# A change to a kernel

A Trainium2 kernel in raw Bass. Each change is traced through the code before it is run; then its result is given, and at the end why.

## The inputs

From the reference program:

~~~python
D_MODEL = 1024
BATCH = 1
SEQ = 256
DEPTH = 1
DEC_BATCH = 8
DEC_SEQ = 8
PAST_LEN = 2048
PAGE_SIZE = 128
SSD_INNER = 2 * D_MODEL
SSD_HEAD_DIM = 64
SSD_HEADS = SSD_INNER // SSD_HEAD_DIM
SSD_STATE = 128
SSD_GROUPS = 4
SSD_HPG = SSD_HEADS // SSD_GROUPS
CONV_K = 4
CONV_DIM = SSD_INNER + 2 * SSD_GROUPS * SSD_STATE
SSD_CHUNK = 128
GLA_HEADS = 4
GLA_KEY_DIM = D_MODEL // 2
GLA_VAL_DIM = D_MODEL
GLA_DK = GLA_KEY_DIM // GLA_HEADS
GLA_DV = GLA_VAL_DIM // GLA_HEADS
GLA_GATE_RANK = 16
GLA_TAU = 16.0
GLA_CHUNK = 64
N_EXPERTS = 16
N_EXPERT_GROUPS = 4
EXPERTS_PER_GROUP = N_EXPERTS // N_EXPERT_GROUPS
TOP_K = 2
EXPERT_FF = D_MODEL // 2
EPS = 1e-6
IN_SIZES = (SSD_INNER, CONV_DIM, SSD_HEADS, GLA_KEY_DIM, GLA_KEY_DIM, GLA_VAL_DIM, GLA_VAL_DIM,
            GLA_GATE_RANK, D_MODEL, D_MODEL)
IN_DIM = sum(IN_SIZES)
IN_OFFSETS = tuple(int(o) for o in np.cumsum(IN_SIZES)[:-1])
kernel_name = "hybrid_ssd_gla_moe_adaln_step"
~~~

The reference program's inputs, by name, type and shape:

~~~text
x_prompt: float32 [1, 256, 1024]
x_sample: float32 [8, 8, 1024]
c_prompt: float32 [1, 1024]
c_sample: float32 [8, 1024]
state_conv: float32 [1, 8, 3, 3072]
state_ssm: float32 [1, 8, 32, 64, 128]
state_gla: float32 [1, 8, 4, 128, 256]
w_ada: float32 [1, 1024, 6144]
b_ada: float32 [1, 6144]
norm1_w: float32 [1, 1024]
w_in: float32 [1, 1024, 10288]
conv_w: float32 [1, 4, 3072]
conv_b: float32 [1, 3072]
dt_bias: float32 [1, 32]
a_log: float32 [1, 32]
d_skip: float32 [1, 32]
ssd_norm_w: float32 [1, 2048]
w_ssd_br: float32 [1, 2048, 1024]
gla_gate_up: float32 [1, 16, 512]
gla_gate_b: float32 [1, 512]
gla_norm_w: float32 [1, 256]
w_gla_br: float32 [1, 1024, 1024]
merge_b: float32 [1, 2048]
w_out: float32 [1, 1024, 1024]
norm2_w: float32 [1, 1024]
w_router: float32 [1024, 16]
router_bias: float32 [16]
w_exp_gate: float32 [1, 16, 1024, 512]
w_exp_up: float32 [1, 16, 1024, 512]
w_exp_down: float32 [1, 16, 512, 1024]
final_norm_w: float32 [1024]
~~~

## The kernel

This version passes the check below. Parts that the changes do not touch are left out, as marked.

~~~python
from contextlib import ExitStack
import numpy as np
import concourse.bass as bass
from concourse import mybir
ALU = mybir.AluOpType
ACT = mybir.ActivationFunctionType
AX = mybir.AxisListType
F32 = mybir.dt.float32
U8 = mybir.dt.uint8
P = 128
D = 1024
KT = D // P
NP_, NS, ST = 256, 8, 8
NSAMP = NS * ST
T = NP_ + NSAMP
NSEQ = 1 + NS
HEADS, HD, NSTATE, GROUPS = 32, 64, 128, 4
PAIRS = HEADS // 2
PPG = PAIRS // GROUPS
GH, GDK, GDV = 4, 128, 256
RANK = 16
CONVK = 4
NX, NBC = 16, 8
# ... lines 24 to 30 stand in the diff
NEG = -3.0e38
LEVELS = [1, 256, 128, 64, 32, 16, 8, 4, 2]
NL = len(LEVELS)
MASKED = LEVELS[2:]
EXTW = CONVK - 1 + NP_ + NS * (CONVK - 1 + ST)
S0 = CONVK - 1 + NP_
SW = CONVK - 1 + ST
V_ADA, V_N1, V_N2, V_FIN, V_CB, V_SSDN, V_MRG = 0, 48, 56, 64, 72, 96, 112
# ... lines 39 to 45 stand in the diff
    def w_in(col, tiles):
        return [("in", col + 256 * i) for i in range(tiles // 2)]
    out = [("ada", c) for c in range(8)]
    out += w_in(W_Q, 4) + w_in(W_K, 4) + w_in(W_V, 8)
    p2 = w_in(W_R, 8) + w_in(W_B, 4) + w_in(W_C, 4) + w_in(W_X, 16)
    for i, c in enumerate(p2):
# ... lines 52 to 65 left out
C_SSD = C_GLA + 4
C_OUT = C_SSD + 8
C_MOE = C_OUT + 4
# ... lines 69 to 74 stand in the diff
    with ctx:
        def sb(name, shape, dt=F32):
            return ctx.enter_context(nc.sbuf_tensor(name, shape, dt))
        def sem(name):
            return ctx.enter_context(nc.semaphore(name))
        ring = sb("ring", [P, R, CH])
        cst = sb("cst", [P, NC])
# ... lines 82 to 84 left out
        hF = sb("hF", [P, KT, T])
        regA = sb("regA", [P, 5632])
# ... lines 87 to 90 left out
        oF = sb("oF", [P, KT, T])
        rF = sb("rF", [P, KT, T])
        bcF = sb("bcF", [P, NBC, T])
        xsF = sb("xsF", [P, NX, T])
# ... lines 95 to 107 left out
        G = sb("G", [P, 9900])
# ... lines 109 to 111 left out
            def take(self, *dims, part=P):
                n = int(np.prod(dims))
                a = self.region[0:part, self.at:self.at + n]
                self.at += n
                assert self.at <= self.width, (self.at, self.width)
                if len(dims) == 2:
                    a = a.rearrange("p (a b) -> p a b", a=dims[0])
                if len(dims) == 3:
                    a = a.rearrange("p (a b c) -> p a b c", a=dims[0], b=dims[1])
                return a
# ... lines 122 to 164 left out
        moe = Carve(G, 9900)
        gbF = moe.take(KT, T)
        rs4 = moe.take(GROUPS, T)
        sgt = moe.take(4, T)
        actF = moe.take(2, 4, T)
        combF = moe.take(T)
        scr = moe.take(3, E)
        bi = moe.take(12, 4)
        pair = moe.take(12, 6)
        gsc = moe.take(3, 4)
        geq = moe.take(3, 4)
        gone = moe.take(3, 4)
        mx = moe.take(3, 1)
        mx2 = moe.take(3, 1)
        mb = moe.take(3, E)
# ... lines 180 to 190 stand in the diff
        def ps(name):
            return ctx.enter_context(nc.psum_tensor(name, [P, 512], F32))
        pj = [ps("pjA"), ps("pjB")]
        b = [ps(f"bank{i}") for i in range(6)]
        ident = cst[:, C_ID:C_ID + P]
        upper = cst[:, C_U:C_U + P]
        after = cst[:, C_R:C_R + P]
        ones = cst[:, C_ONE:C_ONE + P]
        cmask = cst[:, C_CM:C_CM + T]
        dmask = cst[:, C_DM:C_DM + T]
        reset = cst[:, C_RS:C_RS + T]
        upper_s = cst[0:NSAMP, C_US:C_US + NSAMP]
        after_s = cst[0:NSAMP, C_RSS:C_RSS + NSAMP]
# ... lines 204 to 209 stand in the diff
        s_ready = [sem(f"s_ready{i}") for i in range(R)]
        s_ld0 = sem("s_ld0")
        s_ld1 = sem("s_ld1")
# ... lines 213 to 297 left out
        s_rtv = sem("s_rtv")
        s_ctr = sem("s_ctr")
        s_ctc = sem("s_ctc")
        s_cbb = sem("s_cbb")
        s_cbx = sem("s_cbx")
        s_sg = sem("s_sg")
        s_au = sem("s_au")
        s_ac = sem("s_ac")
# ... lines 306 to 312 stand in the diff
            def __init__(self, eng, s, at=0):
                self.eng, self.s, self.n = eng, s, at
            def __call__(self, ins):
                ins.then_inc(self.s, 1)
                self.n += 1
            def wait(self):
                self.eng.wait_ge(self.s, self.n)
# ... lines 320 to 332 left out
        def tile_done(eng, g):
            i, half = tile_chunk(g)
            eng.wait_ge(s_used if half else s_first, i + 1)
        @block.sync
        def _(sp):
            def load(i):
                if i >= R:
                    sp.wait_ge(s_used, i - R + 1)
                sp.dma_start(ring[:, i % R, :], d["w"][i]).then_inc(s_ready[i % R], 16)
            def gla_in(hd):
                if hd:
                    sp.wait_ge(s_o, hd)
                    sp.wait_ge(s_gsa, 8 * hd)
                sp.dma_start(sgi, d["sg"][hd]).then_inc(s_sgi, 16)
            def gla_out(hd, bp):
                sp.wait_ge(s_gsa, 8 * hd + 2 * bp + 2)
                sp.dma_start(d["sg_new"][hd, :, 2 * bp:2 * bp + 2], sgo[:, bp % 2]).then_inc(s_sgo[bp % 2], 16)
# ... lines 350 to 360 left out
            def ssd_out(q):
                sp.wait_ge(s_sa, 2 * q + 2)
                sp.dma_start(d["ss_new"][q], so[:, q % 2]).then_inc(s_sout[q % 2], 16)
                sp.wait_ge(s_pfc, q + 1)
                sp.dma_start(d["ssm_p"][q], fin2[:, q % 2]).then_inc(s_pf_out[q % 2], 16)
# ... lines 366 to 387 left out
            nxt = C_P3 + LEAD
            for q in range(PAIRS):
                while nxt <= C_P3 + 3 * q // 4 + R - 1 and nxt < C_MOE:
                    load(nxt)
                    nxt += 1
                ssd_out(q)
                if q + 2 < PAIRS:
                    ssd_in(q + 2)
            while nxt < C_GLA + 2:
                load(nxt)
# ... lines 398 to 405 stand in the diff
            sp.wait_ge(s_out, 16 * 2)
            sp.wait_ge(s_pst, 16 * GH)
            for i in range(2):
                sp.wait_ge(s_sout[i], 16 * (PAIRS // 2))
                sp.wait_ge(s_pf_out[i], 16 * (PAIRS // 2))
                sp.wait_ge(s_sgo[i], 16 * 8)
        @block.tensor
        def _(pe):
            def chunk(i):
                pe.wait_ge(s_ready[i % R], 16 * (i // R + 1))
                return w8(i)
            def proj(g, rhs=None):
                i, half = tile_chunk(g)
# ... lines 419 to 424 left out
                mm.then_inc(s_used if half else s_first, 1)
            def ada(i, c):
                w = chunk(i)
                for half in range(2):
# ... lines 429 to 432 left out
                    mm.then_inc(s_used if half else s_first, 1)
# ... lines 434 to 551 left out
            def b_turn(t):
                c0, c1, rows = TT[t]
# ... lines 554 to 616 left out
            for q in range(PAIRS):
# ... lines 618 to 643 left out
                x_, xd = xdt[:, q % 2], xdd[:, q % 2]
# ... lines 645 to 693 left out
            def tile(w, half, src, k0, first, last):
# ... lines 695 to 697 left out
                mm.then_inc(s_used if half else s_first, 1)
            pe.wait_ge(s_ev, 80)
            pe.wait_ge(s_onv, 14)
            for c in range(4):
                w = chunk(C_GLA + c)
                for half in range(2):
                    if c:
                        pe.wait_ge(s_mxv, 2 * c + half - 1)
                    tile(w, half, oF, 0, True, True)
            pe.wait_ge(s_ynv, 21)
            for c in range(4):
                for h in range(2):
                    w = chunk(C_SSD + 2 * c + h)
                    for half in range(2):
                        if h == 0:
                            pe.wait_ge(s_mxv, 8 + 2 * (2 * c + half - 2) + 1 if c else 7 + half)
                        tile(w, half, xsF, h * KT, h == 0, h == 1)
            pe.wait_ge(s_mxv, 24)
            for c in range(4):
                w = chunk(C_OUT + c)
                for half in range(2):
                    if c:
                        pe.wait_ge(s_mxv, 24 + 3 * (2 * c + half - 2) + 2)
                    tile(w, half, gbF, 0, True, True)
            norm_sums(2, hF)
            pe.wait_ge(s_h, 2)
            for t, (c0, c1, rows) in enumerate(TT):
                for k in range(KT):
# ... lines 726 to 778 stand in the diff
        def level_of(j):
            hd, lv = divmod(j, NL)
            size = LEVELS[lv]
# ... lines 782 to 785 left out
        def _(act):
            for dst, src in ((cst[:, :], "cst"), (oF[:, :, :], "x"), (scF[:, :, :], "c"), (vec[:, :], "vec"),
                             (lvw[:, :], "lvm")):
                act.dma_start(dst, d[src]).then_inc(s_ld0, 16)
            for dst, src in ((cvs[:, :, :], d["cvs"]), (wdt[:, :, :], d["wdt"]), (wgl[:, :, :], d["wgl"]),
# ... lines 791 to 793 left out
                act.dma_start(dst, src).then_inc(s_ld1, 16)
            act.wait_ge(s_ld0, 16 * 5)
            act.activation(scF[:, :, :], scF[:, :, :], ACT.Silu).then_inc(s_silc, 1)
# ... lines 797 to 803 left out
            act.activation(glr[:, :], b[1][0:RANK, 0:T], ACT.Copy).then_inc(s_glrc, 1)
            def evac(g):
                tile_done(act, g)
                src = pj[g % 2][:, 0:T]
                if g < 4:
                    act.activation(qF[:, g, :], src, ACT.Copy, scale=float(GDK) ** -0.5).then_inc(s_ev, 1)
                elif g < 8:
                    act.activation(kF[:, g - 4, :], src, ACT.Copy).then_inc(s_ev, 1)
# ... lines 812 to 850 left out
            for s in range(N2):
# ... lines 852 to 899 left out
                if 25 <= s < 28:
                    t = s - 25
                    rows = TT[t][2]
# ... lines 903 to 909 left out
            for q in range(PAIRS):
# ... lines 911 to 916 left out
                act.activation(eb, b[1][:, T:512], ACT.Copy).then_inc(s_ebc, 1)
# ... lines 918 to 928 left out
                act.activation(fin2[:, q % 2, :], b[2][:, T:T + P], ACT.Copy).then_inc(s_pfc, 1)
                for t in afterwards:
                    evac(48 + t)
            for g in range(GROUPS):
                act.activation(zF[:, 4 * g:4 * g + 4, :], zF[:, 4 * g:4 * g + 4, :], ACT.Silu).then_inc(s_sil, 1)
# ... lines 934 to 937 left out
            for t in range(8):
                evac(72 + t)
                if t < GROUPS:
                    act.wait_ge(s_ysm, t + 1)
                    act.activation(zF[:, 4 * t:4 * t + 4, :], xsF[:, 4 * t:4 * t + 4, :], ACT.Square).then_inc(s_ysq, 1)
# ... lines 943 to 948 left out
            act.wait_ge(s_rtp, 1)
            act.wait_ge(s_set, 5)
# ... lines 951 to 971 stand in the diff
                for j in (2 * s, 2 * s + 1):
                    if j < NL * GH and j % NL:
# ... lines 974 to 1008 left out
                if s == 22:
                    pool.wait_ge(s_dtv, 4)
                    pool.tensor_tensor(dtm[0:NSAMP], dta[0:NSAMP, 2:3, :].to_broadcast([NSAMP, NS, HEADS]),
                                       seqm.unsqueeze(2).to_broadcast([NSAMP, NS, HEADS]), ALU.mult).then_inc(s_dtm, 1)
            for q in range(PAIRS):
                g = q // PPG
                if q % PPG == 0:
# ... lines 1016 to 1028 left out
                    pool.tensor_tensor(bm[0:NSAMP], bT[0:NSAMP, 2:3, g * P:g * P + P].to_broadcast([NSAMP, NS, P]),
                                       seqm.unsqueeze(2).to_broadcast([NSAMP, NS, P]), ALU.mult).then_inc(s_bm, 1)
                x_ = xdt[:, q % 2]
                o_ = xdd[:, q % 2]
# ... lines 1033 to 1038 left out
                pool.tensor_tensor(byhead(o_[:, 0:2]), byhead(x_[:, 0:2]),
                                   wdec[:, 0:2, hs].unsqueeze(3).to_broadcast([P, 2, 2, HD]), ALU.mult).then_inc(s_xdd, 1)
                pool.tensor_tensor(byhead(o_[:, 2:3]), byhead(x_[:, 0:1]),
                                   wdec[:, 2:3, hs].unsqueeze(3).to_broadcast([P, 1, 2, HD]), ALU.mult).then_inc(s_xdd, 1)
                pool.tensor_tensor(byhead(o_[0:NSAMP, 3:4]), byhead(x_[0:NSAMP, 2:3]),
                                   wdec[0:NSAMP, 3:4, hs].unsqueeze(3).to_broadcast([NSAMP, 1, 2, HD]),
                                   ALU.mult).then_inc(s_xdd, 1)
                pool.wait_ge(s_sin[q % 2], 16 * (q // 2 + 1))
                if q >= 2:
# ... lines 1048 to 1058 stand in the diff
            if g == 0:
                for i in range(2):
                    dve.memset(cbm[64:P, i, NP_:T], 0.0)
            dve.tensor_tensor(o_[:, 0:NP_], b[3][:, 0:NP_], cmask[:, 0:NP_], ALU.mult).then_inc(s_cbc, 1)
            dve.tensor_tensor(o_[0:NSAMP, NP_:T], b[3][0:NSAMP, NP_:T], cmask[0:NSAMP, NP_:T], ALU.mult).then_inc(s_cbc, 1)
            dve.tensor_copy(o_[:, T:T + P], b[3][:, T:T + P]).then_inc(s_cbc, 1)
        @block.vector
        def _(dve):
# ... lines 1067 to 1071 left out
            def norm(n, src, scale_add=None):
                dve.tensor_tensor(hF[:, :, :], src, src, ALU.mult).then_inc(s_nsq, 1)
                dve.wait_ge(s_nss, n)
                dve.tensor_scalar(rst[:, :], b[0][:, 0:T], 1.0 / D, EPS, ALU.mult, ALU.add).then_inc(s_nvar, 1)
                dve.wait_ge(s_nsd, n)
                nv(dve.reciprocal(rst[:, :], rst[:, :]))
                nv.wait()
            def modulate(shift, scale, w):
                nv(dve.scalar_tensor_tensor(modA[:, :, :], mod[:, scale:scale + 8, :], 1.0,
                                            vec[:, w:w + 8].unsqueeze(2).to_broadcast([P, KT, NSEQ]), ALU.add, ALU.mult))
                nv.wait()
# ... lines 1083 to 1087 left out
                nv.wait()
                dve.tensor_tensor(hs, hs, mod[:, shift:shift + 8, 1:].unsqueeze(3).to_broadcast([P, KT, NS, ST]),
                                  ALU.add).then_inc(s_h, 1)
# ... lines 1091 to 1093 left out
            dve.wait_ge(s_used, 8)
# ... lines 1095 to 1125 left out
            def merge(j):
# ... lines 1127 to 1142 left out
                ins = dve.copy_predicated(a[:, 0:NP_], m[:, 0:NP_], bank[:, 0:NP_])
                if size <= ST:
                    ins = dve.copy_predicated(a[0:NSAMP, NP_:T], m[0:NSAMP, NP_:T], bank[0:NSAMP, NP_:T])
# ... lines 1146 to 1157 left out
            def conv(ct):
                c = chan(ct)
                row = ext[:, ct % 2, :]
                dst = bcF[:, ct, :] if ct < 8 else xsF[:, ct - 8, :]
# ... lines 1162 to 1255 left out
            for hd in range(GH):
                for v in range(2):
                    o_ = oF[:, 2 * hd + v, :]
# ... lines 1259 to 1262 left out
            for q in range(PAIRS):
# ... lines 1264 to 1303 left out
                for half in range(2):
                    dve.wait_ge(s_sn, 2 * q + half + 1)
                    bank = b[5] if half == 0 else b[3]
                    o_ = so[:, q % 2, 4 * half:4 * half + 4]
# ... lines 1308 to 1342 left out
            def residual(src, base, t, chain, tmp):
# ... lines 1344 to 1348 left out
                chain.wait()
                chain(dve.tensor_tensor(seqs(x_), seqs(x_), seqs(tmp), ALU.add))
            for t in range(8):
                dve.wait_ge(s_used if t % 2 else s_first, C_OUT + t // 2 + 1)
                residual(pj[t % 2], 16, t, mv, rs4[:, t % 2, :])
            mv.wait()
# ... lines 1355 to 1358 left out
            rt = Chain(dve, s_rtv)
            def step(ins):
                rt(ins)
                rt.wait()
# ... lines 1363 to 1368 left out
            def flat(a):
                return a.rearrange("p a b -> p (a b)")
            bie = flat(bi).rearrange("p (a b) -> p a b", a=3)
            dve.wait_ge(s_rta, 2)
            st.wait()
# ... lines 1374 to 1377 left out
            step(dve.tensor_reduce(flat(gsc).unsqueeze(2), pair, AX.X, ALU.max))
            first_largest(gone, gsc, EG, prio4, geq)
            mb4 = flat(mb).rearrange("p (a b) -> p a b", a=12)
            step(dve.tensor_tensor(mb4, bi, flat(gone).unsqueeze(2).to_broadcast([P, 12, EPG]), ALU.mult))
            step(dve.tensor_scalar(gone, gone, 1.0, -NEG, ALU.subtract, ALU.mult))
            step(dve.tensor_tensor(mb4, mb4, flat(gone).unsqueeze(2).to_broadcast([P, 12, EPG]), ALU.add))
# ... lines 1384 to 1415 stand in the diff
            norm(3, x2)
            for t in range(8):
                dve.scalar_tensor_tensor(hF[:, t, :], x2[:, t, :], vec[:, V_FIN + t:V_FIN + t + 1], rst[:, :],
                                         ALU.mult, ALU.mult).then_inc(s_f, 1)
def constants():
    c = np.zeros((P, NC), np.float32)
# ... lines 1422 to 1433 left out
    r = np.ones(T, np.float32)
# ... lines 1435 to 1437 left out
    c[:NSAMP, C_US:C_US + NSAMP] = us
    c[:NSAMP, C_RSS:C_RSS + NSAMP] = same & (s[:, None] > s[None, :])
# ... lines 1440 to 1445 stand in the diff
        m[:, n, 0:P] = m[:, n, P:2 * P] = blk
        if size <= ST:
            m[:NSAMP, n, NP_:T] = blk[:NSAMP, :NSAMP]
    return c, m.reshape(P, -1).view(np.int32)
def kernel(**inputs):
# ... lines 1451 to 1481 left out
    ds = np.repeat(a["d_skip"][0].reshape(PAIRS, 2), HD, axis=1)
# ... lines 1483 to 1486 left out
    cst, lvm = constants()
# ... lines 1488 to 1498 left out
    outs = {
        "y": (P, KT, T), "conv_new": (P, NCONV, NSEQ * 3), "ssm_p": (PAIRS, NSTATE, P), "gla_p": (GH, GDK, GDV),
        "ss_new": (PAIRS, NSTATE, NS, P), "sg_new": (GH, GDK, NS, GDV),
    }
    nc = _bacc.Bacc("TRN2", target_bir_lowering=False, num_devices=1)
    arrays = {f"in_{k}": np.ascontiguousarray(v) for k, v in arrays.items()}
# ... lines 1505 to 1510 stand in the diff
    y = o["y"].transpose(2, 1, 0).reshape(T, D)
    cv = o["conv_new"].transpose(2, 1, 0).reshape(NSEQ, 3, NCONV * P)
    sp = o["ssm_p"].transpose(0, 2, 1).reshape(1, 1, HEADS, HD, NSTATE)
    ss = o["ss_new"].transpose(2, 0, 3, 1).reshape(1, NS, HEADS, HD, NSTATE)
    sg = o["sg_new"].transpose(2, 0, 1, 3)[None]
    outs_ = (y[None, :NP_], y[NP_:].reshape(NS, ST, D), cv[None, :1], sp, o["gla_p"][None, None], cv[None, 1:], ss, sg)
    return tuple(np.ascontiguousarray(v) for v in outs_)
~~~

## The check

Each version is built for the chip and then run in the instruction-level simulator with its race detector on. The run must end, and the outputs must be finite and agree with the reference within bounds. A version can fail by a data race, a semaphore race, a deadlock, NaN or inf, wrong values, a read of memory that it has not written, or a refusal by the build. The simulator fills memory that was never written with NaN and refuses most reads of bytes that still belong to an earlier tile. The race detector takes semaphore waits and drains, with what follows from them, as order. Queue order serves between TensorE's matmuls and transposes, except in the row-tile case below; on another engine it does not order a compute instruction's write after an earlier compute instruction's read, whatever the distance. It also counts as data races, when nothing orders them, two engines on one PSUM bank and 32-partition quadrant, reads included; two matmuls from different row tiles of one tiling mode into one bank and quadrant; and two Pool instructions in which different Q7 cores both read or both write the same 16 partitions, the cores being counted from each operand's start partition. A wait on an engine's compute instruction covers its earlier compute instructions. Most reads of SBUF or PSUM bytes last written under another tensor's name are refused, padding included.

## Change 1, to the kernel above

~~~diff
--- before.py
+++ after.py
@@ -24,7 +24,10 @@
 NCONV = NX + NBC
 E, EG, EPG, FF = 16, 4, 4, 512
 EPS = 1e-6
-ROUTER_STEPS = 29
+ROUTER_OS = 25
+TOP = 2
+CAP = 96
+XROWS = TOP * T
 TAU = 16.0
 R = 6
 CH = 2048
@@ -39,7 +42,8 @@
 V_CW, V_GB, V_GN, V_DS = 128, 224, 228, 230
 NV = V_DS + PAIRS
 C_ID, C_U, C_R, C_ONE, C_CM, C_DM, C_RS, C_US, C_RSS, C_SEQ, C_PR = 0, 128, 256, 384, 512, 832, 1152, 1472, 1536, 1600, 1608
-NC = C_PR + 16 + 4
+C_YR = C_PR + 16 + 4
+NC = C_YR + 16
 W_Z, W_X, W_B, W_C, W_DT, W_Q, W_K, W_V, W_R, W_GLR, W_GA, W_GB = (
     0, 2048, 4096, 4608, 5120, 5152, 5664, 6176, 7200, 8224, 8240, 9264)
 def weight_order():
@@ -69,6 +73,9 @@
 N_CHUNK = len(ORDER)
 F_SLOT = [5, 9, 14, 18]
 N2 = 32
+DISPATCH_META = 5
+DISPATCH_STEPS = 13
+assert N_CHUNK - C_MOE == 6 * E and R == 6 and XROWS % P == 0
 LEAD = R - 2
 def build(nc, d):
     ctx = ExitStack()
@@ -180,11 +187,30 @@
         eq = moe.take(3, E)
         o1 = moe.take(3, E)
         o2 = moe.take(3, E)
-        comb = moe.take(3, E)
+        os_ = moe.take(3, E)
+        pos = moe.take(3, 3 * E)
+        comb = pos[:, 2]
+        picks = moe.take(3, 3 * E)
+        sel = moe.take(TOP, 9)
+        cnt = moe.take(E)
+        cin = moe.take(E)
+        mf = moe.take(E + 1)
+        meta = sb("meta", [P, E + 1], mybir.dt.int32)
+        idx = sb("idx", [P, TOP, 6], mybir.dt.uint32)
         wr = sb("wr", [P, KT, E])
         rb = sb("rb", [P, E])
         combB = xsF
         yacc = rF
+        hT = regA[:, 2560:5632].rearrange("p (a c) -> p a c", a=3)
+        xsf = xsF[:, :, :].rearrange("p k t -> p (k t)")
+        xe = xsf[:, 0:2048].rearrange("p (b c) -> p b c", b=2)
+        yE = xsf[:, 2048:4096].rearrange("p (b c) -> p b c", b=2)
+        y2 = xsf[:, 0:3072].rearrange("p (a c) -> p a c", a=3)
+        off = oF[:, :, :].rearrange("p k t -> p (k t)")
+        heF = off[:, 0:2 * KT * CAP].rearrange("p (b k c) -> p b k c", b=2, k=KT)
+        bcf = bcF[:, :, :].rearrange("p k t -> p (k t)")
+        sgE = bcf[:, 0:8 * CAP].rearrange("p (b c) -> p b c", b=2)
+        actE = bcf[:, 8 * CAP:16 * CAP].rearrange("p (b c) -> p b c", b=2)
         x2 = zF[:, 0:KT, :]
         osq = regA[:, 0:KT * T].rearrange("p (k t) -> p k t", t=T)
         rsg = gF
@@ -204,6 +230,7 @@
         seqm = cst[0:NSAMP, C_SEQ:C_SEQ + NS]
         prio16 = cst[:, C_PR:C_PR + 16]
         prio4 = cst[:, C_PR + 16:C_PR + 20]
+        yrow = cst[:, C_YR:C_YR + E]
         TT = [(0, P, P), (P, 2 * P, P), (NP_, T, NSAMP)]
         s_first = sem("s_first")
         s_used = sem("s_used")
@@ -306,7 +333,40 @@
         s_dn = sem("s_dn")
         s_ya = sem("s_ya")
         s_f = sem("s_f")
+        s_ht = sem("s_ht")
+        s_htc = sem("s_htc")
+        s_rank = sem("s_rank")
+        s_dsp = sem("s_dsp")
+        s_pad = sem("s_pad")
+        s_xd = sem("s_xd")
+        s_xe = [sem("s_xe0"), sem("s_xe1")]
+        s_xt2 = sem("s_xt2")
+        s_hea = sem("s_hea")
+        s_hev = sem("s_hev")
+        s_esg = sem("s_esg")
+        s_eac = sem("s_eac")
+        s_eya = sem("s_eya")
+        s_eyv = sem("s_eyv")
+        s_yd = [sem("s_yd0"), sem("s_yd1")]
+        s_y12 = [sem("s_y12a"), sem("s_y12b"), sem("s_y12c")]
+        s_cmb = sem("s_cmb")
+        s_yt = sem("s_yt")
+        s_ytc = sem("s_ytc")
         block = ctx.enter_context(nc.Block())
+        last_peel = E // 2 - 1
+        def few(eng):
+            eng.wait_ge(s_dsp, DISPATCH_META)
+            return eng.value_load(meta[0:1, E:E + 1], min_val=0, max_val=T) <= CAP
+        def expert_pairs(eng, body):
+            body(0, True, False)
+            with eng.Fori(1, last_peel) as i:
+                body(i, False, False)
+            body(last_peel, False, True)
+        def expert_slot(j):
+            return (C_MOE + j) % R
+        def expert_chunk(eng, e, j):
+            eng.wait_ge(s_ready[expert_slot(j)], 16 * e + 16 * ((C_MOE + j) // R + 1))
+            return ring[:, expert_slot(j), :]
         def w8(i):
             return ring[:, i % R, :].rearrange("p (k c) -> p k c", k=8)
         class Chain:
@@ -398,8 +458,37 @@
                 nxt += 1
             sp.wait_ge(s_yss, GROUPS)
             sp.dma_start(x2, d["x"]).then_inc(s_x, 16)
-            for i in range(nxt, N_CHUNK):
+            for i in range(nxt, C_MOE + R):
                 load(i)
+            def next_expert(e, j):
+                sp.wait_ge(s_used, 6 * e + (C_MOE + j + 1))
+                sp.dma_start(ring[:, expert_slot(j), :], d["w"][6 * e + (C_MOE + R + j)]).then_inc(
+                    s_ready[expert_slot(j)], 16)
+            def tokens_in(e, v):
+                at = sp.value_load(meta[0:1, bass.ds(e, 1)], min_val=0, max_val=XROWS)
+                sp.dma_start(xe[0:CAP, v], d["xd"][bass.ds(at, CAP), :]).then_inc(s_xe[v], 16)
+            sp.wait_ge(s_pad, 16)
+            sp.wait_ge(s_xd, 16 * 6)
+            with sp.If(few(sp)):
+                for v in range(2):
+                    tokens_in(v, v)
+                def two(i, first, last):
+                    for v in range(2):
+                        e = 2 * i + v
+                        if not last:
+                            sp.wait_ge(s_xt2, e + 1)
+                            tokens_in(e + 2, v)
+                        if not (last and v):
+                            for j in range(6):
+                                next_expert(e, j)
+                        sp.wait_ge(s_eya, e + 1)
+                        sp.wait_ge(s_eyv, e + 1)
+                        sp.dma_start(d["yd"][e], yE[0:CAP, v]).then_inc(s_yd[v], 16)
+                expert_pairs(sp, two)
+            with sp.Else():
+                with sp.Fori(0, E - 1) as e:
+                    for j in range(6):
+                        next_expert(e, j)
             sp.dma_start(d["conv_new"], ncv[:, :, :]).then_inc(s_out, 16)
             sp.wait_ge(s_f, KT)
             sp.dma_start(d["y"], hF[:, :, :]).then_inc(s_out, 16)
@@ -726,53 +815,116 @@
                     mm = pe.matmul(b[1][0:rows, t * E:(t + 1) * E], hF[:, k, c0:c1], wr[:, k, :],
                                    start=(k == 0), stop=(k == KT - 1))
             mm.then_inc(s_rtp, 1)
-            pe.wait_ge(s_rtv, ROUTER_STEPS)
             for t, (c0, c1, rows) in enumerate(TT):
-                mm = pe.transpose(b[2][0:E, c0:c1], comb[0:rows, t, :], ident[0:rows, 0:rows])
-            mm.then_inc(s_ctr, 1)
-            pe.wait_ge(s_ctc, 1)
-            for e in range(E):
-                if e >= 2:
-                    pe.wait_ge(s_cbx, e - 1)
-                pe.matmul(b[4 + e % 2][:, 0:T], ident[0:E, e:e + 1].to_broadcast([E, P]), combF[0:E, :],
-                          start=True, stop=True).then_inc(s_cbb, 1)
-            for e in range(E):
-                i0 = C_MOE + 6 * e
-                for part, (base, done) in enumerate(((0, lambda n: (s_sg, n)), (2, lambda n: (s_au, n)))):
-                    for f in range(4):
-                        n = 4 * e + f
-                        i = i0 + 2 * part + f // 2
-                        w = chunk(i) if f % 2 == 0 else w8(i)
+                for half in range(2):
+                    n = 2 * t + half
+                    if n >= 4:
+                        pe.wait_ge(s_htc, n - 3)
+                    for k in range(4):
+                        mm = pe.transpose(b[2 + n % 4][0:rows, k * P:k * P + P], hF[:, 4 * half + k, c0:c1], ident)
+                    mm.then_inc(s_ht, 1)
+            pe.wait_ge(s_rtv, ROUTER_OS)
+            for t, rows in enumerate((P, P, NSAMP)):
+                for u in range(t):
+                    pe.matmul(b[1][:, 64 + t * E:64 + t * E + E], ones, os_[:, u, :], start=(u == 0), stop=False)
+                pe.matmul(b[1][:, 64 + t * E:64 + t * E + E], upper[0:rows, :], os_[0:rows, t, :],
+                          start=(t == 0), stop=True)
+            for u, rows in enumerate((P, P, NSAMP)):
+                mm = pe.matmul(b[1][:, 64 + 3 * E:64 + 4 * E], ones[0:rows, :], os_[0:rows, u, :],
+                               start=(u == 0), stop=(u == 2))
+            mm.then_inc(s_rank, 1)
+            def turn_tokens(i, v):
+                pe.wait_ge(s_xe[v], 16 * i + 16)
+                for k in range(KT):
+                    mm = pe.transpose(b[k // 4][:, (k % 4) * CAP:(k % 4 + 1) * CAP], xe[0:CAP, v, k * P:k * P + P],
+                                      ident[0:CAP, 0:CAP])
+                mm.then_inc(s_xt2, 1)
+            with pe.If(few(pe)):
+                pe.wait_ge(s_htc, 6)
+                turn_tokens(0, 0)
+                def two(i, first, last):
+                    for v in range(2):
+                        e = 2 * i + v
+                        pe.wait_ge(s_hea, e + 1)
+                        pe.wait_ge(s_hev, e + 1)
+                        for part, used in ((0, s_esg), (1, s_eac)):
+                            if not first:
+                                pe.wait_ge(used, e - 1)
+                            for f in range(4):
+                                if f % 2 == 0:
+                                    w = expert_chunk(pe, e, 2 * part + f // 2).rearrange("p (k c) -> p k c", k=8)
+                                for k in range(KT):
+                                    mm = pe.matmul(b[2 + 2 * part + v][:, f * CAP:(f + 1) * CAP],
+                                                   w[:, k, (f % 2) * P:(f % 2) * P + P], heF[:, v, k, :],
+                                                   start=(k == 0), stop=(k == KT - 1))
+                                if f % 2:
+                                    mm.then_inc(s_used, 1)
+                        if not (last and v):
+                            turn_tokens(i + v, 1 - v)
+                        pe.wait_ge(s_eac, e + 1)
+                        for c in range(2):
+                            w = expert_chunk(pe, e, 4 + c).rearrange("p (k c) -> p k c", k=4)
+                            if not (first and v == 0):
+                                pe.wait_ge(s_eyv if c else s_eya, e)
+                            for k in range(4):
+                                mm = pe.matmul(pj[c][0:CAP, :], actE[:, v, k * CAP:(k + 1) * CAP], w[:, k, :],
+                                               start=(k == 0), stop=(k == 3))
+                            mm.then_inc(s_used, 1)
+                expert_pairs(pe, two)
+                for t, (c0, c1, rows) in enumerate(TT):
+                    pe.wait_ge(s_cmb, 2 * t + 2)
+                    for half in range(2):
+                        n = 2 * t + half
                         if n >= 2:
-                            pe.wait_ge(*done(n - 1))
-                        for k in range(KT):
-                            mm = pe.matmul(b[base + n % 2][:, 0:T], w[:, k, (f % 2) * P:(f % 2) * P + P], hF[:, k, :],
-                                           start=(k == 0), stop=(k == KT - 1))
-                        mm.then_inc(s_used if f % 2 else s_first, 1)
-                for c in range(2):
-                    i = i0 + 4 + c
-                    pe.wait_ge(s_ready[i % R], 16 * (i // R + 1))
-                    wd = ring[:, i % R, :].rearrange("p (k c) -> p k c", k=4)
-                    for t in range(4):
-                        n = 8 * e + 4 * c + t
-                        if n >= 2:
-                            pe.wait_ge(s_ya, n - 1)
+                            pe.wait_ge(s_ytc, n - 1)
                         for k in range(4):
-                            if n == 8 * e:
-                                pe.wait_ge(s_ac, 4 * e + k + 1)
-                            mm = pe.matmul(pj[n % 2][:, 0:T], wd[:, k, t * P:t * P + P], actF[:, e % 2, k, :],
-                                           start=(k == 0), stop=(k == 3))
-                        mm.then_inc(s_first if t == 0 else s_used if t == 3 else s_dn, 1)
+                            at = (4 * half + k) * P
+                            mm = pe.transpose(b[n % 2][:, k * P:k * P + rows], hT[0:rows, t, at:at + P],
+                                              ident[0:rows, 0:rows])
+                        mm.then_inc(s_yt, 1)
+            with pe.Else():
+                pe.wait_ge(s_dsp, DISPATCH_META + 2)
+                pe.wait_ge(s_htc, 6)
+                for t, (c0, c1, rows) in enumerate(TT):
+                    mm = pe.transpose(b[2][0:E, c0:c1], comb[0:rows, t * E:(t + 1) * E], ident[0:rows, 0:rows])
+                mm.then_inc(s_ctr, 1)
+                pe.wait_ge(s_ctc, 1)
+                for e in range(E):
+                    if e >= 2:
+                        pe.wait_ge(s_cbx, e - 1)
+                    pe.matmul(b[4 + e % 2][:, 0:T], ident[0:E, e:e + 1].to_broadcast([E, P]), combF[0:E, :],
+                              start=True, stop=True).then_inc(s_cbb, 1)
+                def two(i, first, last):
+                    for v in range(2):
+                        e = 2 * i + v
+                        for part, used in ((0, s_sg), (1, s_au)):
+                            for f in range(4):
+                                if f % 2 == 0:
+                                    w = expert_chunk(pe, e, 2 * part + f // 2).rearrange("p (k c) -> p k c", k=8)
+                                if not (first and v == 0 and f < 2):
+                                    pe.wait_ge(used, 4 * e + f - 1)
+                                for k in range(KT):
+                                    mm = pe.matmul(b[2 * part + f % 2][:, 0:T], w[:, k, (f % 2) * P:(f % 2) * P + P],
+                                                   hF[:, k, :], start=(k == 0), stop=(k == KT - 1))
+                                mm.then_inc(s_used if f % 2 else s_first, 1)
+                        for c in range(2):
+                            w = expert_chunk(pe, e, 4 + c).rearrange("p (k c) -> p k c", k=4)
+                            for t in range(4):
+                                if not (first and v == 0 and c == 0 and t < 2):
+                                    pe.wait_ge(s_ya, 8 * e + (4 * c + t - 1))
+                                for k in range(4):
+                                    if c == 0 and t == 0:
+                                        pe.wait_ge(s_ac, 4 * e + (k + 1))
+                                    mm = pe.matmul(pj[t % 2][:, 0:T], w[:, k, t * P:t * P + P], actF[:, v, k, :],
+                                                   start=(k == 0), stop=(k == 3))
+                                mm.then_inc(s_dn, 1) if t < 3 else mm.then_inc(s_used, 1)
+                expert_pairs(pe, two)
             norm_sums(3, hF)
-        def down_done(eng, n):
-            e, t = divmod(n, 8)
-            i = C_MOE + 6 * e + 4 + t // 4
-            if t % 4 == 0:
-                eng.wait_ge(s_first, i + 1)
-            elif t % 4 == 3:
-                eng.wait_ge(s_used, i + 1)
+        def down_done(eng, e, c, t):
+            if t < 3:
+                eng.wait_ge(s_dn, 6 * e + (3 * c + t + 1))
             else:
-                eng.wait_ge(s_dn, 4 * e + 2 * (t // 4) + t % 4)
+                eng.wait_ge(s_used, 6 * e + (C_MOE + 5 + c))
         def halves(a, n, size):
             v = a[:, 0:n].rearrange("p (b s) -> p b s", s=size)
             return v[:, :, 0:size // 2], v[:, :, size // 2:size], v
@@ -951,21 +1103,62 @@
             act.activation(scr[:, 0:2, :], b[1][:, 0:2 * E].rearrange("p (a b) -> p a b", a=2),
                            ACT.Sigmoid).then_inc(s_rta, 1)
             act.activation(scr[0:NSAMP, 2, :], b[1][0:NSAMP, 2 * E:3 * E], ACT.Sigmoid).then_inc(s_rta, 1)
-            act.wait_ge(s_ctr, 1)
-            act.activation(combF[0:E, :], b[2][0:E, 0:T], ACT.Copy).then_inc(s_ctc, 1)
-            for e in range(E):
-                act.wait_ge(s_cbb, e + 1)
-                act.activation(combB[:, e, :], b[4 + e % 2][:, 0:T], ACT.Copy).then_inc(s_cbx, 1)
-            for n in range(4 * E):
-                e, f = divmod(n, 4)
-                i = C_MOE + 6 * e + f // 2
-                act.wait_ge(s_used if f % 2 else s_first, i + 1)
-                if n >= 4:
-                    act.wait_ge(s_au, n - 3)
-                act.activation(sgt[:, n % 4, :], b[n % 2][:, 0:T], ACT.Silu).then_inc(s_sg, 1)
+            for n in range(6):
+                t, half = divmod(n, 2)
+                rows = TT[t][2]
+                act.wait_ge(s_ht, n + 1)
+                act.activation(hT[0:rows, t, half * 512:half * 512 + 512], b[2 + n % 4][0:rows, :],
+                               ACT.Copy).then_inc(s_htc, 1)
+            with act.If(few(act)):
+                def first_half(e, v):
+                    act.wait_ge(s_xt2, e + 1)
+                    act.activation(heF[:, v, 0:4, :], b[0][:, 0:4 * CAP].rearrange("p (k c) -> p k c", k=4),
+                                   ACT.Copy).then_inc(s_hea, 1)
+                first_half(0, 0)
+                def two(i, first, last):
+                    for v in range(2):
+                        e = 2 * i + v
+                        act.wait_ge(s_used, 6 * e + (C_MOE + 2))
+                        if not first:
+                            act.wait_ge(s_eac, e - 1)
+                        act.activation(sgE[:, v, :], b[2 + v][:, 0:4 * CAP], ACT.Silu).then_inc(s_esg, 1)
+                        if not (last and v):
+                            first_half(e + 1, 1 - v)
+                        act.wait_ge(s_used, 6 * e + (C_MOE + 5))
+                        if not first:
+                            act.wait_ge(s_yd[v], 16 * i)
+                        act.activation(yE[0:CAP, v, 0:512], pj[0][0:CAP, :], ACT.Copy).then_inc(s_eya, 1)
+                expert_pairs(act, two)
+                for n in range(6):
+                    t, half = divmod(n, 2)
+                    c0, c1, rows = TT[t]
+                    act.wait_ge(s_yt, n + 1)
+                    act.activation(yacc[:, 4 * half:4 * half + 4, c0:c1],
+                                   b[n % 2][:, :].rearrange("p (k c) -> p k c", k=4)[:, :, 0:rows],
+                                   ACT.Copy).then_inc(s_ytc, 1)
+            with act.Else():
+                act.wait_ge(s_ctr, 1)
+                act.activation(combF[0:E, :], b[2][0:E, 0:T], ACT.Copy).then_inc(s_ctc, 1)
+                for e in range(E):
+                    act.wait_ge(s_cbb, e + 1)
+                    act.activation(combB[:, e, :], b[4 + e % 2][:, 0:T], ACT.Copy).then_inc(s_cbx, 1)
+                def two(i, first, last):
+                    for v in range(2):
+                        e = 2 * i + v
+                        for f in range(4):
+                            if f % 2:
+                                act.wait_ge(s_used, 6 * e + (C_MOE + f // 2 + 1))
+                            else:
+                                act.wait_ge(s_first, 4 * e + (C_MOE + f // 2 + 1))
+                            if not (first and v == 0):
+                                act.wait_ge(s_au, 4 * e + (f - 3))
+                            act.activation(sgt[:, f, :], b[f % 2][:, 0:T], ACT.Silu).then_inc(s_sg, 1)
+                expert_pairs(act, two)
             root(3)
         @block.gpsimd
         def _(pool):
+            pool.dma_start(d["xd"][XROWS:XROWS + CAP, :], d["w"][0][0:CAP // 2].rearrange("p (a c) -> (p a) c", a=2)
+                           ).then_inc(s_pad, 16)
             pool.wait_ge(s_ld1, 16 * 8)
             pool.wait_ge(s_ld0, 16 * 5)
             for s in range(N2 + 1):
@@ -1048,11 +1241,30 @@
                     pool.wait_ge(s_sout[q % 2], 16 * (q // 2))
                 pool.tensor_tensor(byhead(so[:, q % 2]), byhead(sn[:, q % 2]),
                                    EB[:, :, hs].unsqueeze(3).to_broadcast([P, NS, 2, HD]), ALU.mult).then_inc(s_sm, 1)
-            pool.wait_ge(s_cbx, E)
-            for n in range(4 * E):
-                e, f = divmod(n, 4)
-                pool.wait_ge(s_au, n + 1)
-                pool.tensor_tensor(actF[:, e % 2, f, :], actF[:, e % 2, f, :], combB[:, e, :], ALU.mult).then_inc(s_ac, 1)
+            pool.wait_ge(s_dsp, DISPATCH_STEPS)
+            pool.wait_ge(s_htc, 6)
+            for t, (c0, c1, rows) in enumerate(TT):
+                for j in range(TOP):
+                    pool.indirect_dma_start(out=d["xd"][:, :],
+                                            out_offset=bass.IndirectOffsetOnAxis(ap=idx[0:rows, j, t:t + 1], axis=0),
+                                            in_=hT[0:rows, t, :], in_offset=None).then_inc(s_xd, 16)
+            with pool.If(few(pool)):
+                for v in range(2):
+                    pool.wait_ge(s_yd[v], 16 * (E // 2))
+                pool.wait_ge(s_xd, 16 * 6)
+                for t, (c0, c1, rows) in enumerate(TT):
+                    for j, dst in enumerate((hT, y2)):
+                        pool.indirect_dma_start(out=dst[0:rows, t, :], out_offset=None,
+                                                in_=d["yd"].rearrange("e r c -> (e r) c"),
+                                                in_offset=bass.IndirectOffsetOnAxis(ap=idx[0:rows, j, 3 + t:4 + t], axis=0)
+                                                ).then_inc(s_y12[t], 16)
+            with pool.Else():
+                pool.wait_ge(s_cbx, E)
+                for e in range(E):
+                    for f in range(4):
+                        pool.wait_ge(s_au, 4 * e + f + 1)
+                        pool.tensor_tensor(actF[:, e % 2, f, :], actF[:, e % 2, f, :], combB[:, e, :],
+                                           ALU.mult).then_inc(s_ac, 1)
         def masked_cb(dve, g):
             dve.wait_ge(s_cb, g + 1)
             o_ = cbm[:, g % 2, :]
@@ -1384,32 +1596,85 @@
             first_largest(o1, mb, E, prio16, eq)
             step(dve.scalar_tensor_tensor(mb, o1, NEG, mb, ALU.mult, ALU.add))
             first_largest(o2, mb, E, prio16, eq)
-            step(dve.tensor_tensor(o1, o1, o2, ALU.add))
-            step(dve.tensor_tensor(o1, o1, scr, ALU.mult))
-            step(dve.tensor_reduce(mx, o1, AX.X, ALU.add))
+            step(dve.tensor_tensor(os_, o1, o2, ALU.add))
+            assert rt.n == ROUTER_OS, rt.n
+            step(dve.tensor_tensor(mb, os_, scr, ALU.mult))
+            step(dve.tensor_reduce(mx, mb, AX.X, ALU.add))
             step(dve.reciprocal(mx, mx))
-            rt(dve.tensor_tensor(comb, o1, mx.to_broadcast([P, 3, E]), ALU.mult))
-            assert rt.n == ROUTER_STEPS, rt.n
-            for e in range(E):
-                for f in range(4):
-                    n = 4 * e + f
-                    i = C_MOE + 6 * e + 2 + f // 2
-                    if e >= 2:
-                        dve.wait_ge(s_used, C_MOE + 6 * (e - 1))
-                    dve.wait_ge(s_sg, n + 1)
-                    dve.wait_ge(s_used if f % 2 else s_first, i + 1)
-                    dve.tensor_tensor(actF[:, e % 2, f, :], sgt[:, n % 4, :], b[2 + n % 2][:, 0:T],
-                                      ALU.mult).then_inc(s_au, 1)
-                for t in range(8):
-                    n = 8 * e + t
-                    down_done(dve, n)
-                    if e == 0:
-                        dve.tensor_copy(yacc[:, t, :], pj[n % 2][:, 0:T]).then_inc(s_ya, 1)
-                    else:
-                        if t == 0:
-                            dve.wait_ge(s_ya, n)
-                        dve.tensor_tensor(yacc[:, t, :], yacc[:, t, :], pj[n % 2][:, 0:T], ALU.add).then_inc(s_ya, 1)
-            dve.wait_ge(s_ya, 8 * E)
+            step(dve.tensor_tensor(comb.rearrange("p (a b) -> p a b", a=3), mb, mx.to_broadcast([P, 3, E]), ALU.mult))
+            ds_ = Chain(dve, s_dsp)
+            def dstep(ins):
+                ds_(ins)
+                ds_.wait()
+            dve.wait_ge(s_rank, 1)
+            ranks = b[1][:, 64:64 + 3 * E].rearrange("p (a b) -> p a b", a=3)
+            dstep(dve.tensor_copy(cnt, b[1][:, 64 + 3 * E:64 + 4 * E]))
+            dstep(dve.tensor_tensor_scan(cin, ones[:, 0:E], cnt, 0.0, ALU.mult, ALU.add))
+            dstep(dve.tensor_tensor(mf[:, 0:E], cin, cnt, ALU.subtract))
+            dstep(dve.tensor_reduce(mf[:, E:E + 1], cnt, AX.X, ALU.max))
+            dstep(dve.tensor_copy(meta[:, :], mf))
+            assert ds_.n == DISPATCH_META, ds_.n
+            for n, first_row in ((0, mf[:, 0:E]), (1, yrow)):
+                dstep(dve.tensor_tensor(pos[:, n].rearrange("p (a b) -> p a b", a=3), ranks,
+                                        first_row.unsqueeze(1).to_broadcast([P, 3, E]), ALU.add))
+            for j, o_ in enumerate((o1, o2)):
+                dstep(dve.tensor_tensor(picks, pos, flat(o_).unsqueeze(1).to_broadcast([P, 3, 3 * E]), ALU.mult))
+                dstep(dve.tensor_reduce(sel[:, j, :].unsqueeze(2),
+                                        picks.rearrange("p a (b c) -> p (a b) c", b=3), AX.X, ALU.add))
+            dstep(dve.tensor_scalar(sel[:, :, 0:6], sel[:, :, 0:6], -1.0, None, ALU.add))
+            dstep(dve.tensor_copy(idx[:, :, :], sel[:, :, 0:6]))
+            assert ds_.n == DISPATCH_STEPS, ds_.n
+            with dve.If(few(dve)):
+                def second_half(e, v):
+                    dve.wait_ge(s_xt2, e + 1)
+                    dve.tensor_copy(heF[:, v, 4:8, :], b[1][:, 0:4 * CAP].rearrange("p (k c) -> p k c", k=4)
+                                    ).then_inc(s_hev, 1)
+                second_half(0, 0)
+                def two(i, first, last):
+                    for v in range(2):
+                        e = 2 * i + v
+                        dve.wait_ge(s_used, 6 * e + (C_MOE + 4))
+                        dve.wait_ge(s_esg, e + 1)
+                        dve.tensor_tensor(actE[:, v, :], sgE[:, v, :], b[4 + v][:, 0:4 * CAP], ALU.mult).then_inc(s_eac, 1)
+                        if not (last and v):
+                            second_half(e + 1, 1 - v)
+                        dve.wait_ge(s_used, 6 * e + (C_MOE + 6))
+                        if not first:
+                            dve.wait_ge(s_yd[v], 16 * i)
+                        dve.tensor_copy(yE[0:CAP, v, 512:1024], pj[1][0:CAP, :]).then_inc(s_eyv, 1)
+                expert_pairs(dve, two)
+                for t, (c0, c1, rows) in enumerate(TT):
+                    dve.wait_ge(s_y12[t], 32)
+                    dve.tensor_scalar(hT[0:rows, t, :], hT[0:rows, t, :], sel[0:rows, 0, 6 + t:7 + t], None,
+                                      ALU.mult).then_inc(s_cmb, 1)
+                    dve.wait_ge(s_cmb, 2 * t + 1)
+                    dve.scalar_tensor_tensor(hT[0:rows, t, :], y2[0:rows, t, :], sel[0:rows, 1, 6 + t:7 + t],
+                                             hT[0:rows, t, :], ALU.mult, ALU.add).then_inc(s_cmb, 1)
+                dve.wait_ge(s_ytc, 6)
+            with dve.Else():
+                def two(i, first, last):
+                    for v in range(2):
+                        e = 2 * i + v
+                        for f in range(4):
+                            if not first:
+                                dve.wait_ge(s_used, 6 * e + (C_MOE - 6))
+                            dve.wait_ge(s_sg, 4 * e + (f + 1))
+                            if f % 2:
+                                dve.wait_ge(s_used, 6 * e + (C_MOE + 3 + f // 2))
+                            else:
+                                dve.wait_ge(s_first, 4 * e + (C_MOE + 3 + f // 2))
+                            dve.tensor_tensor(actF[:, v, f, :], sgt[:, f, :], b[2 + f % 2][:, 0:T],
+                                              ALU.mult).then_inc(s_au, 1)
+                        for t in range(8):
+                            down_done(dve, e, t // 4, t % 4)
+                            if first and v == 0:
+                                dve.tensor_copy(yacc[:, t, :], pj[t % 2][:, 0:T]).then_inc(s_ya, 1)
+                            else:
+                                if t == 0:
+                                    dve.wait_ge(s_ya, 8 * e)
+                                dve.tensor_tensor(yacc[:, t, :], yacc[:, t, :], pj[t % 2][:, 0:T], ALU.add).then_inc(s_ya, 1)
+                expert_pairs(dve, two)
+                dve.wait_ge(s_ya, 8 * E)
             for t in range(8):
                 residual(yacc[:, t, :], 40, t, mv, rs4[:, t % 2, :])
             mv.wait()
@@ -1440,6 +1705,7 @@
     c[:NSAMP, C_SEQ:C_SEQ + NS] = (s[:, None] // ST) == np.arange(NS)[None, :]
     c[:, C_PR:C_PR + 16] = 16 - np.arange(16)
     c[:, C_PR + 16:C_PR + 20] = 4 - np.arange(4)
+    c[:, C_YR:C_YR + E] = CAP * np.arange(E)
     m = np.zeros((P, len(MASKED), T), np.uint8)
     for n, size in enumerate(MASKED):
         blk = (i[:, None] // size == i[None, :] // size) & (i[:, None] % size < size // 2) & (i[None, :] % size >= size // 2)
@@ -1505,6 +1771,8 @@
     d = {k[3:]: nc.dram_tensor(k, v.shape, mybir.dt.from_np(v.dtype), kind="ExternalInput").ap() for k, v in arrays.items()}
     for k, shape in outs.items():
         d[k] = nc.dram_tensor(f"out_{k}", shape, F32, kind="ExternalOutput").ap()
+    d["xd"] = nc.dram_tensor("xd", (XROWS + CAP, D), F32, kind="Internal").ap()
+    d["yd"] = nc.dram_tensor("yd", (E, CAP, D), F32, kind="Internal").ap()
     build(nc, d)
     r = _run(nc, [arrays], core_ids=[0]).results[0]
     o = {k: np.asarray(r[f"out_{k}"]) for k in outs}
~~~

### Trace

**Step 1. Hunks in order.**
- Constants: ROUTER_OS=25, TOP=2, CAP=96, XROWS=640. `cst` widens by 16 columns, C_YR.
- Carves: os_, pos, picks, sel, cnt, cin, mf in G. New tensors meta and idx. Views hT on regA, xe/yE/y2 on xsF, heF on oF, sgE/actE on bcF.
- 23 or so semaphores and the helpers `few`, `expert_pairs`, `expert_slot`, `expert_chunk`.
- SP: expert weights by loop, token loads from `xd`, stores to `yd`.
- PE: hF transposes into b[2..5], rank matmuls in b[1], a sparse branch and a dense branch.
- ACT: hT copies, gate, half of each evacuation. Pool: pad DMA, scatter, gather. DVE: dispatch, act product, combine.
- DRAM: `xd` (736,1024), `yd` (16,96,1024).

**Step 2. Do the views fit?** The moe carve up to actF is 2560+1280+1280+2560=7680, and combF makes 8000. The old small tiles through o2 reach 8402. os_ 48, pos 144, picks 144, sel 18, cnt 16, cin 16 and mf 17 give 8805, under 9900. hT takes columns 2560..5632 of regA, exactly its end, and osq ends at 2560. xsF has 5120 columns: yE ends at 4096, y2 at 3072. heF needs 1536 of oF's 2560, actE ends at 1536 of bcF's 2560. All are views of one tensor each, so no byte changes name.

**Step 3. Step counts.** The old total was 29 with five instructions from `o1+o2` on, so 24 precede it, and os_ is step 25, as the assert says. Dispatch: copy, scan, subtract, max, meta copy = 5; two pos adds = 7; two picks of two each = 11; minus one and idx copy = 13. Both asserts hold.

**Step 4. Is the rank arithmetic right?** `upper` and `ones` are lhsT, so tile t receives all earlier tiles plus a cumulative sum over its own rows; the -1.0 fits a sum that includes the row itself. `upper` is filled in left-out lines. Each column group in b[1] finishes before the next `start` clears bits, and cleared bits leave data alone. K=64 for the last tile still writes 128 output partitions, so `ranks` holds no unwritten rows. The scan gives state*1+cnt, and subtracting cnt gives the first row. pos holds (xd row, yd row, weight); reducing `p (a b) c` over 16 gives nine columns: 0:3 xd row, 3:6 yd row, 6:9 weight. idx and `sel[..., 6 + t]` use them so. `comb = pos[:, 2]` is written before picks. For t=2, rows 64 up may hold odd values, but each stays in its own partition and the DMAs take `[0:rows]`.

**Step 5. hT transposes.** n=0..3 use b[2..5]. n=4 reuses b[2] behind `s_htc` ≥1, n=5 behind 2. Could an older reader still hold b[2..5]? PE has passed `pe.wait_ge(s_h, 2)`, after DVE's norm(2), which waits for ACT's root, so SSD-stage reads on both engines lie behind it. Rank writes in b[1] follow `s_rtv` 25, itself behind both sigmoids (`s_rta` 2).

**Step 6. Does xd get fully written before a read?** 320 tokens times two give 640 distinct rows. Rows 640..735 come from the pad: w[0][0:48] of 2048 becomes 96 by 1024. A read at most starts at 640 and ends at 736. SP waits `s_pad` 16 and `s_xd` 96, the total of six scatters. Scatter addresses are unique by rank and stay below the pad rows. The six scatters share no wait among themselves; by address they are disjoint. A detector that takes the whole `d["xd"][:, :]` as each one's write would object, but no printed rule says so.

**Step 7. Weight loop.** Slot (C_MOE+j)%6 repeats per expert. Chunk C_MOE+6e+j has quotient e+(C_MOE+j)//6, matching `expert_chunk`. next_expert(0,0) waits s_used C_MOE+1, loads C_MOE+6. Trip e=14 loads expert 15; e=15 is skipped by `not (last and v)`. Sparse PE raises s_used at f=1,3 of both parts and at both down chunks: six per expert.

**Step 8. Token slots.** PE for e=0 turns e=1 with `turn_tokens(i + v, 1 - v)` = (0,1): s_xe[1] ≥16. For e=1: (1,0): s_xe[0] ≥32. Middle i=3, v=1: e+1=8, slot 0, ≥80, the fifth load of that slot. SP refills xe[v] with e+2 only after s_xt2 ≥ e+1, so one load per semaphore is in flight. Last trip i=7 loads nothing, and e=12, 13 loaded 14 and 15.

**Step 9. Banks and buffers in the sparse loop.** b[0]/b[1] are rewritten for e+1 after s_hea and s_hev ≥ e+1. At the first use, b[1] may still be read by pos adds at dispatch steps 6, 7; PE's `few` covers only step 5. Yet s_xe[0] needs SP, which needs s_xd, which needs `s_dsp` 13, so this closes. b[2+v] and b[4+v] wait for s_esg/s_eac ≥ e-1, the reader two back. pj waits for s_eya/s_eyv ≥ e. heF[1-v] is rewritten after s_xt2 ≥ e+2, behind PE's matmuls of e-1. sgE[v] waits s_eac ≥ e-1. actE[v] at e waits s_used 6e+C_MOE+4, past the down matmuls of e-2. yE[v] waits s_yd[v] ≥16i on both writers.

**Step 10. A cycle?** PE for e: gate, up, turn e+1, down. ACT: silu e, half e+1, evacuate e. DVE: product e, half e+1, evacuate e. Down needs s_eac e+1, issued before DVE's half wait. The turn needs a token load SP issued a trip earlier. SP waits s_xt2 e+1, already raised, then s_used through the last down. Nothing points backward.

**Step 11. Gather and combine.** y2 covers xe and part of yE. Pool waits s_yd[v] ≥128 for both, which follows each yE store and, through s_eya, PE's xe reads. hT is overwritten after `s_xd` 96. s_y12[t] takes two DMAs, awaited at 32. DVE scales, waits s_cmb 2t+1, adds; PE waits 2t+2. Transposes to b[0]/b[1] reuse behind s_ytc n-1. ACT copies only `0:rows` columns into yacc. DVE waits s_ytc 6 before residual, so norm_sums(3) meets a free b[0].

**Step 12. Dense branch.** s_first rises four per expert, matching `4 * e + (C_MOE + f // 2 + 1)`; s_dn six, matching down_done. PE waits on s_au and s_ya match 4e+f-1 and 8e+4c+t-1. SP loads for e=0..14. Every engine reads the same meta word, so all take the same side.

**Step 13. Operands.** The Vector adds take one PSUM input each; matmul outputs are at most 512 fp32 columns; Pool touches no PSUM. Growth in SBUF is about 180 bytes plus padding. The full semaphore list is partly unseen; roughly 23 are added.

**Step 14. Weighing.** No fault was found. The riskiest new access is the gather into y2 over xe and yE, closed by `pool.wait_ge(s_yd[v], 16 * (E // 2))`. What remains is the treatment of indirect writes to xd and unseen fills. The forecast is a pass.

Verdict before the run: it passes the check (chance of passing: 75 in 100).

### Result

The version passed the check.

## Why change 1 passed

A near version failed with a data race:

~~~text
PsumBankConflict: PSUM bank conflict (core 0): PE WRITE(bank1) and the earlier DVE READ(bank1) both use PSUM bank 3, partitions 0-31, and nothing orders them: the earlier instruction is DVE instruction #731 and engine PE is only synchronized with DVE instructions through #729.
Prior Instruction I-8099 : DVE TensorTensor wait:S[s_dsp]>=6 out=[dt.float32@G_set+8498:[[9900, 128], [1, 48]]] in=[dt.float32@bank1_set+64:[[512, 128], [1, 48]], dt.float32@cst_set+1628:[[1644, 128], [0, 3], [1, 16]]] op=AluOpType.add  update:S[s_dsp]++1
[cut]
~~~

From that version to this one:

~~~diff
--- before.py
+++ after.py
@@ -27,5 +27,5 @@
 ROUTER_OS = 25
 TOP = 2
-CAP = 64
+CAP = 96
 XROWS = TOP * T
 TAU = 16.0
@@ -884,4 +884,5 @@
                         mm.then_inc(s_yt, 1)
             with pe.Else():
+                pe.wait_ge(s_dsp, DISPATCH_META + 2)
                 pe.wait_ge(s_htc, 6)
                 for t, (c0, c1, rows) in enumerate(TT):
@@ -1260,12 +1261,9 @@
             with pool.Else():
                 pool.wait_ge(s_cbx, E)
-                def two(i, first, last):
-                    for v in range(2):
-                        e = 2 * i + v
-                        for f in range(4):
-                            pool.wait_ge(s_au, 4 * e + (f + 1))
-                            pool.tensor_tensor(actF[:, v, f, :], actF[:, v, f, :], combB[:, bass.ds(e, 1), :].rearrange("p a t -> p (a t)"),
-                                               ALU.mult).then_inc(s_ac, 1)
-                expert_pairs(pool, two)
+                for e in range(E):
+                    for f in range(4):
+                        pool.wait_ge(s_au, 4 * e + f + 1)
+                        pool.tensor_tensor(actF[:, e % 2, f, :], actF[:, e % 2, f, :], combB[:, e, :],
+                                           ALU.mult).then_inc(s_ac, 1)
         def masked_cb(dve, g):
             dve.wait_ge(s_cb, g + 1)
~~~

The weakest place is b[1]. DVE's two pos adds, dispatch steps 6 and 7, read `ranks` there, while `few(pe)` waits only for `DISPATCH_META`, 5. In the Else branch PE's gate loop writes `b[2 * part + f % 2]`, so part 0, f=1 hits b[1]; `if not (first and v == 0 and f < 2)` skips its only reader wait. `pe.wait_ge(s_dsp, DISPATCH_META + 2)`, 7, covers both adds.

The near version lacks that line. Its message names bank1, with DVE #731 waiting `s_dsp>=6`, output at G 8498 and yrow at 1628: the second add (pos starts at 8450, plus 48). PE was synchronized only through #729, likely step 5. The write is not identified; the gate matmul is the likely one, because in the sparse branch `turn_tokens` reaches b[1] only behind `s_xe`, `s_xd` and `s_dsp` 13.

CAP also went from 64 to 96, which likely changed the branch taken. If this run went sparse, the new wait itself was not exercised; the sparse chain ordered b[1] there.

The rule, two engines on one bank and quadrant, is in the message and in the Trainium skill's PSUM page, which reports a hardware error and wrong reads on trn2.

The trace in hindsight. The forecast was right. Step 9 decided it: it saw that "PE's `few` covers only step 5" and closed the sparse branch through `s_xd` and `s_dsp` 13, which holds. Step 12 checked the counts of the dense branch but did not ask the same b[1] question there, so the wait for 7 was passed over; step 14 then ranked the y2 gather as riskiest.

Carve sums, 13 dispatch steps, 23 semaphores and the 80 of step 8 recount correctly.

Steps 4, 5 and 13 rested on left-out lines: the `upper` fill, `root` and the full semaphore list. The pass settles that the build accepts the semaphores, and that the scatters into `d["xd"][:, :]`, which Pool issues before its branch, raise no race.

To carry over. When a change branches on a value read early from a chain of steps, check in each branch that the first write to a PSUM bank waits for the chain's last reader of that bank, not only for the step that produced the branch value.
